# A change to a kernel

A Trainium2 kernel in Tile. Each change is traced through the code before it is run; then its result is given, and at the end why.

## The inputs

From the reference program:

~~~python
D_MODEL = 1024
BATCH = 1
SEQ = 256
DEPTH = 2
GRID_W = 64
CTX_LEN = 256
CONV_DIM = 512
CONV_WIDTH = 31
NA_HEADS = 8
NA_HEAD_DIM = 64
NA_DIM = NA_HEADS * NA_HEAD_DIM
NA_KH_MAX = 8
NA_KW = 16
C_HEADS = 16
C_KV_HEADS = 4
C_GROUP = C_HEADS // C_KV_HEADS
C_HEAD_DIM = 64
C_WINDOW = 128
C_BLOCK = 128
ROPE_BASE = 10000.0
N_GROUPS = 4
EXPERTS_PER_GROUP = 4
N_EXPERTS = N_GROUPS * EXPERTS_PER_GROUP
TOP_K = 2
D_EXPERT = 256
LN_EPS = 1e-5
NEG_INF = -1e30
kernel_name = 'hybrid_conv_natten_swa_hmoe_dit'
_drawn_inputs = setup_inputs
def setup_inputs(seed: int = 0) -> dict:
    key = jax.random.key(seed)
    ks = iter(jax.random.split(key, 32))
    f32 = jnp.float32
    n_even = (DEPTH + 1) // 2
    n_odd = DEPTH // 2
    beta = (8.0 * DEPTH) ** -0.25
    ab_cols = 2 * CONV_DIM + 3 * NA_DIM
    gqa_cols = (C_HEADS + 2 * C_KV_HEADS) * C_HEAD_DIM
    def nrm(shape, scale):
        return jax.random.normal(next(ks), shape, f32) * scale
    return {
        'x': nrm((BATCH, SEQ, D_MODEL), 1.0),
        'c': nrm((BATCH, D_MODEL), 1.0),
        'ctx': nrm((BATCH, CTX_LEN, D_MODEL), 1.0),
        'c_ctx': nrm((D_MODEL,), 1.0),
        'ada_w': nrm((DEPTH, D_MODEL, 6 * D_MODEL), 0.5 * D_MODEL ** -0.5),
        'ada_b': nrm((DEPTH, 6 * D_MODEL), 0.02),
        'ln_g': 1.0 + nrm((DEPTH, 2, D_MODEL), 0.02),
        'ln_b': nrm((DEPTH, 2, D_MODEL), 0.02),
        'ab_w_in': nrm((n_even, D_MODEL, ab_cols), D_MODEL ** -0.5),
        'ab_b_in': nrm((n_even, ab_cols), 0.02),
        'conv_w': nrm((n_even, CONV_WIDTH, CONV_DIM), CONV_WIDTH ** -0.5),
        'conv_b': nrm((n_even, CONV_DIM), 0.02),
        'conv_ln_g': 1.0 + nrm((n_even, CONV_DIM), 0.02),
        'conv_ln_b': nrm((n_even, CONV_DIM), 0.02),
        'na_rpb': nrm((n_even, NA_HEADS, 2 * NA_KH_MAX - 1, 2 * NA_KW - 1), 0.1),
        'ab_w_out': nrm((n_even, CONV_DIM + NA_DIM, D_MODEL), beta * (CONV_DIM + NA_DIM) ** -0.5),
        'ab_b_out': nrm((n_even, D_MODEL), 0.02),
        'gqa_w_in': nrm((n_odd, D_MODEL, gqa_cols), D_MODEL ** -0.5),
        'gqa_sink': nrm((n_odd, C_HEADS), 0.5),
        'gqa_w_out': nrm((n_odd, C_HEADS * C_HEAD_DIM, D_MODEL), beta * (C_HEADS * C_HEAD_DIM) ** -0.5),
        'router_group': nrm((DEPTH, D_MODEL, N_GROUPS), D_MODEL ** -0.5),
        'router_expert': nrm((DEPTH, D_MODEL, N_EXPERTS), D_MODEL ** -0.5),
        'exp_w_gate': nrm((DEPTH, N_EXPERTS, D_MODEL, D_EXPERT), D_MODEL ** -0.5),
        'exp_w_up': nrm((DEPTH, N_EXPERTS, D_MODEL, D_EXPERT), D_MODEL ** -0.5),
        'exp_w_down': nrm((DEPTH, N_EXPERTS, D_EXPERT, D_MODEL), beta * D_EXPERT ** -0.5),
    }
def setup_inputs(seed=0):
    import zlib
    import numpy as np
    out = dict(_drawn_inputs(seed))
    spreads = {}
    factors = {'ctx': 5.114,
     'ada_b': 6.403,
     'ab_b_in': 8.0,
     'conv_b': 8.0,
     'conv_ln_g': 52.905,
     'conv_ln_b': 51.701,
     'na_rpb': 64.0,
     'ab_b_out': 8.0,
     'gqa_sink': 64.0}
    for name, (base, spread) in spreads.items():
        noise = np.random.default_rng([zlib.crc32(name.encode()), seed]).standard_normal(out[name].shape)
        drawn = base * np.exp(spread * noise) if base else spread * noise
        out[name] = jnp.asarray(drawn.astype(out[name].dtype))
    for name, factor in factors.items():
        out[name] = (out[name] * factor).astype(out[name].dtype)
    return out
~~~

## The kernel

This version passes the check below. Parts that the changes do not touch are left out, as marked.

~~~python
from contextlib import ExitStack, contextmanager
from itertools import chain
import numpy as np
import concourse.bass as bass
import concourse.bacc as bacc
import concourse.tile as tile
from concourse import mybir
from concourse.bass_utils import run_bass_kernel_spmd
F32 = mybir.dt.float32
F32R = mybir.dt.float32r
BF = mybir.dt.bfloat16
I32 = mybir.dt.int32
# ... lines 13 to 44 left out
UNITS = [[0, 1, 2, 3], [4], [5], [6, 7], [8, 9], [10, 10, 11, 12], [13, 14, 15, 15]]
KEEP = 4, 5
# ... lines 47 to 56 left out
def order(tasks, room, done, busy, look):
    room = {k: [0.] * n for k, n in room.items()}
    left = {k: len(t[2]) for k, t in tasks.items()}
    after = {}
# ... lines 61 to 63 left out
    end, ready, out = {}, {k: 0. for k, n in left.items() if not n}, []
    def finish(k, e):
        end[k] = e
# ... lines 67 to 78 left out
    while ready:
        c = []
        for k, r in ready.items():
            e, _, _, takes, _, rank = tasks[k]
            if all(room[x] for x in takes):
                c.append((max([r, busy[e]] + [room[x][0] for x in takes]), rank, k))
        t, _, k = min(c)
        e = tasks[k][0]
        t, _, k = min((x for x in c if tasks[x[2]][0] == e and x[0] <= t + look.get(e, 0)), key=lambda x: (x[1], x[0]))
# ... lines 88 to 102 left out
def plan1():
    o, n, N, R = {}, 0, len(UNITS), RANK1
# ... lines 105 to 110 left out
    at = {}
    for x, c in ORDER1:
        at[x, c] = n
# ... lines 114 to 161 left out
def plan0():
    o, n, N, R = {}, 0, len(UNITS0), RANK0
# ... lines 164 to 169 left out
    at = {}
    for x, c in ORDER0:
        at[x, c] = n
# ... lines 173 to 181 left out
    for u, e in enumerate(UNITS0):
# ... lines 183 to 196 left out
        add("m5", (u,), [("DVE", 1.1, [late, ("act", u, 1), ("turn", u, 2) if u >= N - TAIL0 else None] + [("base", i, 1) for i in range(4)], ["y"] if u < N - TAIL0 else [], [])], b + 12)
        for f in range(2):
            add("down", (u, f), [("PE", 1.8, [("hT", u, 1), ("down", u, 0, 0) if f else None] +
                                  [("dma", at[x, 2], 0) for x in experts(e)], ["mm"], [("raw", m)] if f else []),
                                 ("DVE", .6, [("m5", u, 0)], [], [("mm", 1)])], b + 14 + f)
        if u < N - TAIL0:
            add("scatter", (u,), [("POOL", 1., [("down", u, 1, 1)], [], [])], b + 16)
            add("put", (u,), [("DMA", 1.5, [("scatter", u, 0)], [], [("y", 1)])], b - 100)
    for u in range(N - TAIL0, N):
        add("turn", (u,), [("DVE", 1.8, [("late", 3, 0), ("mm", N - 2, 1 + 2 * (u - N + TAIL0), 0), ("scatter", N - 1 - TAIL0, 0) if u == N - 1 else None], ["raw"], []), ("PE", 1.8, [], ["mm"], []),
                           ("ACT", .5, [], [], [("mm", 1)])], u * 12 - 18)
    for t in range(4):
        add("loads", (t,), [("L", .1, [("put", N - 1 - TAIL0, 0), ("loads", t - 1, 0) if t else None, ("mm", N - 1, 1, 0), ("down", N - 2, 1, 0)], ["raw"], []),
                            ("DMA", 2.91, [], [], []), ("L", .1, [], [], [])], N * 12 - 20 + t)
# ... lines 211 to 214 left out
    room = dict(raw=13, P0=1, P1=1, mm=4, tp=2, xg=3, X=3, sl=2, y=3)
    busy = {"PE": 0., "ACT": 0., "DVE": 1., "POOL": .7, "DMA": 0., "SP": 0., "L": 0., "": 0.}
    return [k[:-1] for k in order(o, room, done, busy, LOOK0)]
class Kern:
    def __init__(self, ctx, tc, d, out):
        self.tc, self.nc, self.d, self.out = tc, tc.nc, d, out
        self.C = ctx.enter_context(tc.tile_pool(name="consts", bufs=1))
# ... lines 222 to 225 left out
        self.free = [(raw, f"w{i}", 1 << 30) for i in range(NRAW)]
        self.big = ctx.enter_context(tc.tile_pool(name="big", bufs=1))
        self.ps = ctx.enter_context(tc.tile_pool(name="ps", bufs=1, space=PS))
        self.dram = ctx.enter_context(tc.tile_pool(name="dram", bufs=1, space=DR))
        ctx.enter_context(tc.manual_schedule())
        self.tiles = {}
        self.issued = 0
        self.after = {}
# ... lines 234 to 239 left out
        self.W = None
    @contextmanager
    def mixer(self):
        with self.tc.tile_pool(name="hl", bufs=1) as self.hl:
# ... lines 244 to 250 left out
        self.W = old
    def pump(self):
        while self.issued < min(len(self.stream), self.limit):
            r = next((r for r in self.free if self.issued < r[2]), None)
# ... lines 255 to 262 left out
            else:
# ... lines 264 to 266 left out
                self.halves.append((a[:, 1], b[:, 1]))
# ... lines 268 to 277 left out
    def lend(self, end, *areas):
        self.free += [(self.big, f"x{i}", end) for i in areas]
        self.lent = True
        self.pump()
    def lend_parts(self, end, *names):
        self.free += [(self.wsp, x, end) for x in names]
# ... lines 284 to 286 left out
        self.free = [r for r in self.free if r[0] is self.raw]
# ... lines 288 to 293 left out
        t, self.held = self.tiles.pop(min(self.tiles) if i is None else i)
        return t
    def release(self, held=None):
        held = held or self.held
        if self.lent or held[0] is self.raw:
            self.free.append(held)
# ... lines 300 to 315 left out
    def split_steps(self, n):
        w, held = self.take(), self.held
        h, l = self.part("wh"), self.part("wl")
        for i in range(n):
# ... lines 320 to 322 left out
            if i == n - 1:
                self.wq.append((h, l))
# ... lines 325 to 334 left out
    def tp(self):
        return self.ps.tile([128, 512], F32, name="tp", bufs=2)
    def pv(self):
        return self.ps.tile([128, 512], F32, name="pv", bufs=1)
    def aux(self):
        return self.ps.tile([128, 512], F32, name="aux", bufs=1)
# ... lines 341 to 344 left out
    def rowload(self, pool, name, src, n, bufs=1):
# ... lines 346 to 348 left out
    def load_consts(self):
# ... lines 350 to 361 left out
        self.adat, last = P.tile([128, 4, 512], F32, name="adar"), P.tile([128, 512], F32, name="ada4")
# ... lines 363 to 379 left out
    def ada_all(self):
        nc = self.nc
        for l in range(2):
            for g in range(3):
                p = self.aux()
# ... lines 385 to 395 left out
    def ada_done(self, l, g, rows):
        nc = self.nc
        t = self.aux()
# ... lines 399 to 415 left out
    def ada(self, n):
        for _ in range(n):
            self.ada_flush()
            next(self.adag, None)
# ... lines 420 to 423 left out
    def bcast_mod(self, o, g, j0, c, bank=None, add=None, halves=(0, 1)):
        nc = self.nc
        for h in halves:
            p = self.row_mod((bank or self.pv)(), g, j0, c, h)
# ... lines 428 to 453 left out
        self.nc.scalar.activation(self.C.tile([128, 1], F32, name="tab"), self.ident[:, 0:1], f)
    def transposes(self, src, k0, p=None):
        p = self.tp() if p is None else p
# ... lines 457 to 466 left out
    def inproj0(self, M, bo):
        nc, d, W = self.nc, self.d, self.W
# ... lines 469 to 471 left out
        uh = self.hl.tile([128, 8, 512], F32R, name="H")
        ul = self.hl.tile([128, 8, 512], F32R, name="L")
# ... lines 474 to 485 left out
        w, held = self.take(), self.held
# ... lines 487 to 506 left out
        acc = self.area(0, [4, 2, 256])
        qT = M.tile([128, 4, 512], F32, name="qT")
        v = M.tile([128, 4, 512], F32, name="v")
        def conv(i):
            def tap(t):
                src, w = hp[:, i, :, t:t + 256], cw[:, i, t:t + 1]
                if t == 0:
                    nc.vector.tensor_scalar(acc[:, i], src, w, cbv[:, 0, i:i + 1], op0=OP.mult, op1=OP.add)
                else:
                    nc.vector.scalar_tensor_tensor(acc[:, i], src, w, acc[:, i], op0=OP.mult, op1=OP.add)
            for t in range(31):
                self.bgq.append(lambda t=t: tap(t))
# ... lines 519 to 534 left out
        for c in range(8):
            w = parts[c]
            p = [self.mm(), self.mm()]
            for kt in range(8):
                for s in range(2):
                    sl = slice(kt * 256 + s * 128, kt * 256 + s * 128 + 128)
                    self.mm3(p[s], (w[0][:, sl], w[1][:, sl]), (uh[:, kt], ul[:, kt]), kt == 0, kt == 7)
# ... lines 542 to 552 left out
            parts.append(self.split())
            self.bg(TAPS_IN[c])
        pv = [self.mm() for _ in range(4)]
        for half in range(2):
            w = parts[8 + half]
            for t in range(4):
                for k in range(4):
                    kt = half * 4 + k
                    sl, ts = slice(k * 512, k * 512 + 512), slice(t * 128, t * 128 + 128)
                    self.mm3(pv[t], (uh[:, kt, ts], ul[:, kt, ts]), (w[0][:, sl], w[1][:, sl]), kt == 0, kt == 7)
            self.ada(ADA_IN[8 + half])
            self.bg(TAPS_IN[8 + half])
        for t in range(4):
            nc.scalar.copy(v[:, t, :], pv[t])
        return qT, kT, v, acc
    def attend(self, jobs, scores, vap, out, pa=None, sinks=None, hook=None):
        nc, W = self.nc, self.W
        S, P, T, R = {}, {}, {}, {}
# ... lines 571 to 591 left out
        def flip(i):
            nk = jobs[i][2]
            t = self.tp()
# ... lines 595 to 599 left out
        def pv(j):
            nk = jobs[j][2]
            po = self.pv()
            for k in range(nk // 128):
                for s in range(2):
                    nc.tensor.matmul(po[64 * s:64 * s + 64, :128], vap(jobs[j + s], k),
                                     T[j + s][:, k * 128:(k + 1) * 128], start=(k == 0),
                                     stop=(k == nk // 128 - 1), skip_group_check=True)
            del T[j], T[j + 1]
            return lambda: out(jobs[j], po)
        for i in range(n + 5):
# ... lines 611 to 621 left out
            if i % 2 and 0 <= i - 5 < n:
                done = pv(i - 5)
# ... lines 624 to 627 left out
    def attn0(self, M, bo, qT, kT, v, acc):
        nc, d, W = self.nc, self.d, self.W
        cath = self.hl.tile([128, 8, 512], F32R, name="H")
        catl = self.hl.tile([128, 8, 512], F32R, name="L")
# ... lines 632 to 634 left out
        def load_rp():
            hp = len(rp)
            rp.append(ra[:, hp % 2])
# ... lines 638 to 643 left out
        def scores(j):
# ... lines 645 to 648 left out
            if h % 2 == 0:
                both.extend(self.mm() for _ in range(2))
# ... lines 651 to 665 left out
        def hook(i):
            if i in WO_AT0:
                wo.append(self.split_steps(8))
            while i % 2 == 0 and wo and next(wo[0], self) is self:
                wo.pop(0)
            self.bg(TAPS_AT[i] if i < len(TAPS_AT) else 0)
            for _ in range(CONV_AT.count(i)):
                next(ln)
            if i % 2 == 1 and i // 2 < 16:
                self.ada(ADA_AT[i // 2])
            if i > 32:
                banks.append(self.mm())
# ... lines 678 to 683 left out
        def cstats(t):
            p = self.tp()
            for i in range(4):
                nc.tensor.transpose(p[:, i * 128:(i + 1) * 128], acc[:, i, t // 2, t % 2 * 128:t % 2 * 128 + 128],
# ... lines 688 to 694 left out
        def conv_ln():
# ... lines 696 to 704 left out
            for i in range(4):
                p = self.tp()
# ... lines 707 to 712 left out
        for t in range(4):
            self.bgq.append(lambda t=t: cstats(t))
        ln = conv_ln()
        self.attend(jobs, scores, vap, out, pa, hook=hook)
        assert not self.bgq
        return cath, catl, ln, banks
    def outproj(self, l, cath, catl, tiles, order, base, hook=None, bias=None, banks=None):
        nc, T = self.nc, len(tiles)
        st, ends = {}, {}
# ... lines 722 to 726 left out
        def prod(p, t, g, w, ks, start, stop):
            col = tiles[t][0]
            for k in ks:
                kt, sl = 4 * g + k, slice(k * 512, k * 512 + 512)
                self.mm3(p, (cath[:, kt, col:col + 128], catl[:, kt, col:col + 128]), (w[0][:, sl], w[1][:, sl]),
                         bias is None and start and k == 0, stop and k == 3, bias is not None)
        def end(t, h, ps):
            r = self.nt(tiles[t][1])
            s = r[:, h * 512:h * 512 + 512]
            o = base(t, h, ps)
            yield
            if l:
                nc.vector.tensor_tensor(s, s, o, op=OP.add)
            else:
                nc.vector.scalar_tensor_tensor(s, s, ALPHA, o, op0=OP.mult, op1=OP.add)
            yield
            if h == 0:
                st[t] = self.C.tile([128, 2, 6], F32, name="bst", bufs=4)
            nc.vector.bn_stats(st[t][:, h], s)
            if h == 0:
                return
            rs = self.ln_rs(st[t])
            next(rs)
            yield
            next(rs)
            yield
            rs = next(rs)
            yield
            nc.scalar.activation(r[:, :512], r[:, :512], AF.Identity, scale=rs[:, 0:1], bias=rs[:, 1:2])
            nc.vector.tensor_scalar(r[:, 512:], r[:, 512:], rs[:, 0:1], rs[:, 1:2], op0=OP.mult, op1=OP.add)
        if l:
            *steps, td, lg = self.tokens1()
        p = banks or [bank(0) for _ in range(T)]
        for n, g in enumerate(order[:2]):
            w = self.wq.pop(0)
            for t in range(T):
# ... lines 763 to 765 left out
                if n:
                    for _ in end(t, 0, p[t]):
                        pass
            if n == 0:
                self.wq.append(self.split())
                self.wq.append(self.split(bufs=[self.area(i, [2048], F32R) for i in ((0, 1) if l else (0, 2))], low=l == 0))
        name = {x: f"{x}{i}" for x, i in self.turn.items()}
        if l == 0:
            *steps, td, lg = self.tokens(tiles)
# ... lines 775 to 782 left out
        for t in range(T):
# ... lines 784 to 797 left out
            ends = end(t, 1, p)
            next(ends)
            if l == 0 and t:
                b = back(t - 1)
                next(b)
                if t == T - 1:
                    next(b)
                    next(ends)
                    next(b)
                    for _ in ends:
                        pass
                for _ in b:
                    pass
            for _ in ends:
                pass
            if l == 0 and t == T - 2:
                next(choose)
        if l:
            assert self.issued == self.at1[LENT1]
            self.free.append((self.hl, "H1", self.issued + 1))
        self.lend(len(self.stream) if l else self.end0 + 2, 0, 1 if l else 2)
        if l:
# ... lines 820 to 822 left out
            return td, lg
# ... lines 824 to 826 left out
        next(choose)
        for _ in back(T - 1):
# ... lines 829 to 834 left out
        return td, lg
    def affine(self, l):
        nc = self.nc
        gb = self.C.tile([128, 2, 8, 2], F32, name="gbt")
        g = self.lnc[:, l, 0, 0][:, :, None].to_broadcast([128, 8, 2])
        b = self.lnc[:, l, 0, 1][:, :, None].to_broadcast([128, 8, 2])
        nc.vector.tensor_tensor(gb[:, 0], self.mods[l][:, 4], g, op=OP.mult)
        nc.vector.tensor_tensor(gb[:, 1], self.mods[l][:, 4], b, op=OP.mult)
        nc.vector.tensor_tensor(gb[:, 1], gb[:, 1], self.mods[l][:, 3], op=OP.add)
        return gb
# ... lines 845 to 851 left out
    def tokens1(self):
        nc, W, P = self.nc, self.W, self.nc.gpsimd
        gb = self.affine(1)
        lg = self.C.tile([128, 2, 20], F32, name="lg")
        R = W.tile([128, 512], F32, name="pexp", bufs=5)
        R, self.lgt = R[:, :256].rearrange("p (k n) -> p k n", k=8), R[:, 256:].rearrange("p (t n) -> p t n", t=2)
        nc.vector.tensor_tensor(R, self.rout[:, 1], gb[:, 0, :, 1:2].to_broadcast([128, 8, 32]), op=OP.mult)
        td = [[], []]
        q = self.pv()
        self.logits(q, self.rout[:, 1], lambda kt: gb[:, 1, kt, 1:2])
# ... lines 862 to 868 left out
        def token(E, t, h):
            n = self.nt(2 + t)
            s = slice(h * 512, h * 512 + 512)
            x[t, h] = self.C.tile([128, 512], F32, name=("rope", "ada4")[h]) if t else W.tile([128, 512], F32, name="pexp", bufs=5)
# ... lines 873 to 885 left out
        def high(t, h):
            s = slice(h * 512, h * 512 + 512)
            nc.scalar.copy(td[0][t][:, s], x[t, h])
        def low(t, h):
            s = slice(h * 512, h * 512 + 512)
            nc.vector.tensor_tensor(td[1][t][:, s], x[t, h], td[0][t][:, s].bitcast(F32), op=OP.subtract)
        def first():
# ... lines 893 to 897 left out
            q.append(self.pv())
            logits(0)
            self.m5p = [self.row_mod(self.mm(), 4, 2, 1, h) for h in range(2)]
        def second():
            w = whole(0)
            next(w)
            p = turn(1)
            hl = [self.C.tile([128, 2, 1024], F32R, name=n) for n in ("N0", "adar")]
            for a, y in zip(td, hl):
# ... lines 907 to 911 left out
            next(w)
# ... lines 913 to 916 left out
            q.append(self.aux())
# ... lines 918 to 927 left out
        return first, second, td, lg
# ... lines 929 to 942 left out
    def tokens(self, tiles):
        nc, C = self.nc, self.C
        l, T = 0, 4
        gb = self.affine(0)
        lg = C.tile([128, T, 20], F32, name="lg")
        tT = self.part("wh").bitcast(F32).rearrange("p (a k n) -> p a k n", a=2, k=8)
        td = self.dram.tile([T * 128, 1024], F32, name="td")
        tr = self.part("wl").bitcast(F32).rearrange("p (a n) -> p a n", a=2)
        choose = self.choose(lg, T, [2, 3, 4])
        def forward(t):
            col, row, c = tiles[t]
            n = self.nt(row)
            for h in range(2):
                p = self.transposes(n, 4 * h)
                for k in range(4):
                    kt = 4 * h + k
                    o, i = tT[:, t % 2, kt], p[:, k * 128:(k + 1) * 128]
                    if h:
                        nc.scalar.activation(o, i, AF.Identity, bias=gb[:, 1, kt, c:c + 1], scale=gb[:, 0, kt, c:c + 1])
                    else:
                        nc.vector.tensor_scalar(o, i, gb[:, 0, kt, c:c + 1], gb[:, 1, kt, c:c + 1],
                                                op0=OP.mult, op1=OP.add)
        def back(t):
            x = tT[:, t % 2]
            p = self.pv()
# ... lines 968 to 986 left out
            if t == T - 1:
                next(choose)
            if t != T - 2:
                copies()
            (nc.scalar if t == T - 1 else nc.gpsimd).dma_start(td[t * 128:(t + 1) * 128, :], tt)
        return forward, back, choose, td, lg
    def small(self, name, shape, dt=F32):
        return self.C.tile([128] + shape, dt, name=f"r{name}")
    def choose(self, lg, T, ends):
# ... lines 996 to 999 left out
        for j in ends:
            B, S = 5 * (j - i), [128, j - i, 4, 4]
# ... lines 1002 to 1019 left out
    def front(self, lg, O, M, T):
        nc, V, tl = self.nc, self.nc.vector, self.small
        pr = self.pv()
# ... lines 1023 to 1032 left out
        R = pr[:, :T * 16].rearrange("p (t e) -> p t e", e=16)
# ... lines 1034 to 1055 left out
        return R, pr[:, 128:144], lambda: next(weights)
# ... lines 1057 to 1066 left out
        V.tensor_tensor(c2, by(key, 0), by(key, 1), op=OP.is_gt)
        V.reduce_sum(posn, c2, axis=AX.X)
        V.tensor_tensor(c2, by(posn, 0), by(e16, 1), op=OP.is_equal)
        V.tensor_tensor(c2, c2, by(e16, 0), op=OP.mult)
# ... lines 1071 to 1089 left out
    def route(self, lg):
        nc, W, C, V = self.nc, self.W, self.C, self.nc.vector
        T, E = 4, len(UNITS0)
        N, cb = T * 128, self.cb
# ... lines 1094 to 1100 left out
        rt = dict(idx=idx, dst=dst, O=O, cs=tl("cs", [E]))
# ... lines 1102 to 1114 left out
        def table(o, n):
            p = self.tp()
# ... lines 1117 to 1122 left out
            self.slots(pis, N, idx[:, e], dst[:, e], sf[:, :, e])
# ... lines 1124 to 1128 left out
        def late():
# ... lines 1130 to 1132 left out
            _, r = nc.values_load_multi_w_load_instructions(pi[0:1, 4:16], engines=[mybir.EngineType.SP], min_val=0,
# ... lines 1134 to 1164 left out
    def slots(self, c, N, idx, dst, f):
# ... lines 1166 to 1168 left out
        V.scalar_tensor_tensor(f[:, 1], c[:, 2], float(N), f[:, 0], op0=OP.mult, op1=OP.add)
        V.scalar_tensor_tensor(f[:, 1], c[:, 3], -4.0 * N, f[:, 1], op0=OP.mult, op1=OP.add)
        V.tensor_scalar(dst, f[:, 1], 4.0 * N, None, op0=OP.add)
        return idx, dst
    def gather(self, td, idx_col):
        xg = self.W.tile([128, 1024], F32, name="xg", bufs=3)
        self.gathered = self.nc.gpsimd.indirect_dma_start(out=xg, out_offset=None, in_=td[:, :],
# ... lines 1176 to 1184 left out
    def h_t(self, h, p):
        for k in range(2):
            self.nc.tensor.transpose(p[:, k * 128:(k + 1) * 128], h[:, k * 128:(k + 1) * 128], self.ident)
        yield
        hT = self.W.tile([128, 2, 128], F32, name="hT", bufs=2)
        self.nc.scalar.copy(hT, p[:, :256].rearrange("p (k s) -> p k s", k=2))
        yield hT
    def down(self, p, hT, w, f):
# ... lines 1193 to 1199 left out
    def moe(self, td, rt, m5base, m5rows, consts):
        nc, W, V = self.nc, self.W, self.nc.vector
        S, N = 512, len(UNITS0)
# ... lines 1203 to 1216 left out
        def gather(u):
            xg[u] = self.gather(td, rt["idx"][:, u:u + 1])
# ... lines 1219 to 1229 left out
        def mm(u, k):
            if k == 0:
                P[u] = self.pv() if u % 2 else self.aux()
# ... lines 1233 to 1237 left out
        def act(u):
            hs[u] = W.tile([128, 256], F32, name="sl", bufs=2)
# ... lines 1240 to 1243 left out
        def h_t(u):
            for x in self.h_t(hs.pop(u), self.mm()):
                hT[u] = x
                yield
# ... lines 1248 to 1250 left out
        def down(u, f):
            if u == N - 1 and f == 0:
                self.first = [self.mm() for h in range(2)]
                for i in range(TAIL0 - 1):
                    self.comb(0, i, self.first)
            w, give = chunks(dw, u, 2)
            p = self.mm()
            self.down(p, hT[u], w, f)
# ... lines 1259 to 1267 left out
        def turn(u):
# ... lines 1269 to 1277 left out
            if u == N - 1:
# ... lines 1279 to 1299 left out
        def late(i):
            next(rt["late"])
            if i == len(LATE0) - 1:
                next(consts)
# ... lines 1304 to 1310 left out
        kinds = dict(gather=gather, tr=tr, mm=mm, act=act, hT=h_t, m5=rows, down=down, scatter=scatter, late=late, resid=resid, base=m5base,
                     turn=turn, loads=loads)
        run = {}
        for k in plan0():
            if k[0] in kinds:
                if k not in run:
                    run[k] = kinds[k[0]](*k[1:])
                next(run[k])
        assert not steps
        self.overflow(4, S, td, rt, m5rows)
    def scatter(self, yd, y, dst, S, st=None):
        i = self.nc.gpsimd.indirect_dma_start(out=yd[:, :], out_offset=bass.IndirectOffsetOnAxis(ap=dst, axis=0),
                                              in_=y, in_offset=None, bounds_check=2 * S - 1, oob_is_err=False)
        if st is not None:
            for o in st:
                self.tc.declare_no_dep(i.ins, o.ins, reason="rows of other tokens")
            st.append(i)
    def overflow(self, T, S, td, rt, m5rows):
        nc, tc, W, V = self.nc, self.tc, self.W, self.nc.vector
        some = nc.values_load(rt["xi"][0:1, 16:17], min_val=0, max_val=16 * T)
        with tc.If(some > 0):
            for e in range(16):
                n = nc.values_load(rt["xi"][0:1, e:e + 1], min_val=0, max_val=T)
                with tc.If(n > 0):
# ... lines 1335 to 1342 left out
                    with tc.For_i(0, n, 1):
                        V.tensor_scalar(ov, ov, -128.0, None, op0=OP.add)
                        p = self.pv()
# ... lines 1346 to 1352 left out
                        xg = self.gather(td, ix)
# ... lines 1354 to 1357 left out
                        p = self.aux()
                        for k in range(4):
                            self.gate_up(p, lambda kt: x[:, kt], ws[k // 2:k // 2 + 1], k)
                        sl = W.tile([128, 256], F32, name="sl", bufs=2)
                        nc.scalar.activation(sl, p[:, 0:256], AF.Silu)
                        V.tensor_tensor(sl, p[:, 256:512], sl, op=OP.mult)
                        *_, hT = self.h_t(sl, self.pv())
                        y = m5rows(f[:, 0])
                        for h in range(2):
                            p = self.tp()
                            self.down(p, hT, ws[2:3], h)
# ... lines 1369 to 1371 left out
                        p = self.tp()
# ... lines 1373 to 1377 left out
                        for t in range(T):
                            for h in range(2):
                                p = self.tp()
# ... lines 1381 to 1384 left out
        W, V = self.W, self.nc.vector
# ... lines 1386 to 1393 left out
    def route1(self, lg, m5):
        nc, W, V = self.nc, self.W, self.nc.vector
# ... lines 1396 to 1400 left out
        for h in range(2):
            nc.scalar.copy(m5[:, h * 512:h * 512 + 512], self.m5p[h])
# ... lines 1403 to 1424 left out
        _, r = nc.values_load_multi_w_load_instructions(pi[0:1, KEEP[1]:16], engines=[mybir.EngineType.SP], min_val=0, max_val=15)
# ... lines 1426 to 1454 left out
        tb = tl("tb", [len(UNITS), 2])
        rt = dict(slots=slots, O=O, tok=tb[:, :, 0], w=tb[:, :, 1], wt=wt)
        def table(G, u):
            p = self.tp()
# ... lines 1459 to 1465 left out
        def copy(p, u):
            V.tensor_copy(tb[:, u], p[:, 0:2])
        def rest():
            rt["Rs"], rt["xi"] = room(cb[:, C_TAB + 16:C_TAB + 32])
        rt.update(table=table, copy=copy, rest=rest)
        yield rt
    def fetch(self, td, G, kt, n):
        p = self.tp()
        for i in range(4):
            self.nc.tensor.matmul(p[:, :n], td[i // 2][i % 2][:, kt * 128:kt * 128 + 128], G[:, i % 2, :n], start=(i == 0),
                                  stop=(i == 3))
        return p[:, :n]
    def moe1(self, td, route, m5):
        nc, W, V = self.nc, self.W, self.nc.vector
        iota = self.cb[:, C_IOTA + 1:C_IOTA + 257]
        acc = [[self.mm() for f in range(2)] for t in range(2)]
        X = [self.hl.tile([128, 8, 256], F32, name="H0")]
        N = len(UNITS)
        G = {0: next(route)}
        def rows(g, kt):
            n = min(256, 128 * (N - 2 * g))
            p = self.fetch(td, G[g], kt, n)
            if (g, kt) == (1, 0):
                X.append(self.hl.tile([128, 8, 256], F32, name="H1"))
# ... lines 1490 to 1494 left out
        next(route)
        rt = next(route)
        self.table(AF.Silu)
        P, gu, hs, hT, dw, Cs, ys, gb = {}, {}, {}, {}, {}, {}, {}, []
        def mm(u, k):
            e = experts(UNITS[u])
            if k == 0:
                P[u] = self.aux()
# ... lines 1503 to 1506 left out
            if k % 2:
                for _, held in gu.pop(u).values():
                    self.release(held)
            yield
        def act(u):
            sl = W.tile([128, 256], F32, name="sl", bufs=2)
            nc.scalar.activation(sl, P[u][:, 0:256], AF.Silu)
            if u == N - 1:
                assert self.issued == len(self.stream)
                r = self.free.pop(0)
                gb.append(r[0].tile([128, 2, 1024], F32, name=r[1]))
                for i, name in enumerate(("ln_g", "ln_b")):
                    x = self.d[name][1, 1]
                    nc.sync.dma_start(gb[0][:, i], bass.AP(tensor=x.tensor, offset=x.offset, ap=[[0, 128], [1, 1024]]))
                self.table(AF.Sqrt)
            yield
            V.scalar_tensor_tensor(sl, P.pop(u)[:, 256:512], rt["w"][:, u:u + 1], sl, op0=OP.mult, op1=OP.mult)
            hs[u] = sl
            yield
        def h_t(u):
            for x in self.h_t(hs.pop(u), self.pv()):
                hT[u] = x
                yield
        def onehot(u):
            Cs[u] = W.tile([128, 256], F32R, name="C", bufs=2)
            V.tensor_scalar(Cs[u], iota, rt["tok"][:, u:u + 1], None, op0=OP.is_equal)
            yield
        def down(u, f):
            if f == 0:
                dw[u] = {x: (self.take(self.at1[x, 2]), self.held) for x in experts(UNITS[u])}
            p = self.aux() if (u, f) == (N - 1, 1) else self.pv()
            self.down(p, hT[u], [dw[u][x][0] for x in UNITS[u]], f)
            if f:
                for _, held in dw.pop(u).values():
# ... lines 1541 to 1547 stand in the diff
            nc.scalar.copy(hi, y)
            yield
            lo = W.tile([128, 512], F32R, name="yl", bufs=2)
            (V if u == N - 1 else nc.gpsimd).tensor_tensor(lo, y, hi.bitcast(F32), op=OP.subtract)
            ys[u, f] = hi, lo
            yield
        def comb(u, f):
            for i, y in enumerate(ys[u, f]):
                for t in range(2):
                    nc.tensor.matmul(acc[t][f], Cs[u][:, t * 128:t * 128 + 128], y, start=False,
                                     stop=(u == N - 1 and i == 1), skip_group_check=True)
# ... lines 1559 to 1568 left out
        def resid(i):
            s = slice(i % 2 * 512, i % 2 * 512 + 512)
            n = self.nt(2 + i // 2)[:, s]
            V.tensor_tensor(n, n, self.gb1[:, 0, s], op=OP.mult)
            yield
            V.tensor_tensor(acc[i // 2][i % 2], n, self.gb1[:, 1, s], op=OP.add)
            yield
        def lend():
            self.lend(len(self.stream), 4)
            yield
        def rest():
            rt["rest"]()
# ... lines 1581 to 1595 stand in the diff
        some = nc.values_load(rt["xi"][0:1, 16:17], min_val=0, max_val=32)
        with tc.If(some > 0):
            for e in range(16):
                n = nc.values_load(rt["xi"][0:1, e:e + 1], min_val=0, max_val=2)
                with tc.If(n > 0):
                    ws = [r[0].tile([128, 2048], F32, name=r[1]) for r in self.free[:3]]
                    for i, w in enumerate(ws):
                        nc.sync.dma_start(w, self.d["exp"][1, e, :, i * 2048:(i + 1) * 2048])
                    ov = W.tile([128, T], F32, name="ov")
# ... lines 1605 to 1607 left out
                    wk = W.tile([128, T], F32, name="ovk")
                    V.tensor_tensor(we[:, :, 1], rt["O"][:, 0, :, e], rt["wt"][:, 0], op=OP.mult)
                    V.tensor_tensor(wk, rt["O"][:, 1, :, e], rt["wt"][:, 1], op=OP.mult)
                    V.tensor_tensor(we[:, :, 1], we[:, :, 1], wk, op=OP.add)
                    with tc.For_i(0, n, 1):
                        V.tensor_scalar(ov, ov, -128.0, None, op0=OP.add)
                        G = self.C.tile([128, T, 256], F32R, name="rout")
                        for t in range(T):
                            V.tensor_scalar(G[:, t, :128], iota[:, :128], ov[:, t:t + 1], None, op0=OP.is_equal)
# ... lines 1617 to 1636 stand in the diff
                            for k in range(2):
                                o = k * 1024 + f * 512
                                nc.tensor.matmul(p, h[:, k, :], ws[2][:, o:o + 512], start=(k == 0), stop=(k == 1))
                            y = self.C.tile([128, 512], F32, name="ada4")
                            V.tensor_tensor(y, p, m5[:, f * 512:f * 512 + 512], op=OP.mult)
# ... lines 1642 to 1648 stand in the diff
        def load(h):
            x[h] = self.W.tile([128, 2, 512], F32, name="rgb")
            for i, name in enumerate(("ln_g", "ln_b")):
                a = self.d[name][l, 0, h * 512:h * 512 + 512]
                (nc.scalar if h else nc.gpsimd).dma_start(x[h][:, i], bass.AP(tensor=a.tensor, offset=a.offset, ap=[[0, 128], [1, 512]]))
        def step(h, row, first):
            if first:
                nc.gpsimd.tensor_scalar(x[h], x[h], ALPHA, 0.0, op0=OP.mult, op1=OP.add)
            n = self.nt(row)[:, h * 512:h * 512 + 512]
# ... lines 1658 to 1660 left out
        for h in range(2):
            o += [lambda h=h, i=i, row=r: step(h, row, i == 0) for i, (_, r, _) in enumerate(tiles)]
            if h == 0:
                o.append(lambda: load(1))
        return o
    def join_load(self, yd, t):
        if t == 0:
            self.zs = {}
        self.zs[t] = z, _ = self.borrow()
# ... lines 1670 to 1679 left out
    def comb(self, t, i, p):
        y, c, _ = list(self.last.values())[i]
# ... lines 1682 to 1686 left out
        n, (z, held) = self.nt(t), self.zs.pop(t)
# ... lines 1688 to 1690 left out
        nc, C = self.nc, self.C
# ... lines 1692 to 1702 left out
    def u1(self, wt):
        nc, W = self.nc, self.W
        self.limit = self.end1
        gb = self.C.tile([128, 2, 8, 2], F32, name="gbt")
        for i in range(2):
            v = self.lnc[:, 0, 1, i]
            nc.vector.tensor_tensor(gb[:, i], self.mods[1][:, 1], v[:, :, None].to_broadcast([128, 8, 2]), op=OP.mult)
        nc.vector.tensor_tensor(gb[:, 1], gb[:, 1], self.mods[1][:, 0], op=OP.add)
        self.uh, self.ul = ([self.hl.tile([128, 4, 512], F32R, name=f"{x}{i}") for i in range(2)] for x in "HL")
        def sums(t):
# ... lines 1713 to 1718 left out
            next(rs)
# ... lines 1720 to 1724 left out
        def half(t, h):
# ... lines 1726 to 1728 left out
            for k in range(4):
                kt = 4 * h + k
                q, a, b = p[:, k * 128:(k + 1) * 128], gb[:, 0, kt, c:c + 1], gb[:, 1, kt, c:c + 1]
# ... lines 1732 to 1744 left out
        def comb(t, p):
            ps[t] = p
            for i in range(TAIL0):
                self.comb(t, i, p)
        ps = {0: self.comb(0, TAIL0 - 1, self.first)}
        comb(1, [self.mm(), self.mm()])
        comb(2, [self.pv(), self.aux()])
# ... lines 1752 to 1759 left out
        self.wq.append(self.split(pool=True))
        lo = []
        for t in range(4):
            a, b = half(t, 0), half(t, 1)
            next(a)
            if t < 3:
                rs = sums(t + 1)
            next(a)
            if t < 3:
                norm(t + 1, rs)
            if t:
                next(lo.pop())
            if t < 2:
                self.join_second(t + 2, wt)
            next(b)
            next(b)
            if t == 0:
                comb(3, [self.mm(), self.mm()])
            next(a)
            lo.append(b)
            if t == 3:
                next(b)
            if t:
                yield t - 1
        for *_, held in self.last.values():
            self.release(held)
        yield 3
        for held in self.held1:
            self.release(held)
    def inproj1(self, u1):
        nc, W, d = self.nc, self.W, self.d
# ... lines 1791 to 1794 left out
        def rope(dst, src, t2=None):
            p = self.tp()
# ... lines 1797 to 1804 left out
        for t in u1:
# ... lines 1806 to 1808 left out
            for kt in range(8):
                sl = slice(kt * 256, kt * 256 + 256)
                self.mm3(p[:, :256], (uh[kt // 4][:, kt % 4, ts], ul[kt // 4][:, kt % 4, ts]), (w[0][:, sl], w[1][:, sl]),
                         kt == 0, kt == 7)
            nc.scalar.copy(v[:, t, :], p[:, :256])
        def proj(w, off, s):
            p = self.mm()
            for kt in range(8):
                sl = slice(kt * 256 + off, kt * 256 + off + 128)
                self.mm3(p[:, :s.stop - s.start], (w[0][:, sl], w[1][:, sl]), (uh[kt // 4][:, kt % 4, s], ul[kt // 4][:, kt % 4, s]),
# ... lines 1819 to 1848 left out
        for h in range(2):
            hs = slice(h * 512, h * 512 + 512)
            gb = self.nt(h).rearrange("p (i n) -> p i n", i=2)
            for i, name in enumerate(("ln_g", "ln_b")):
                a = d[name][0, 1, hs]
                nc.scalar.dma_start(gb[:, i], bass.AP(tensor=a.tensor, offset=a.offset, ap=[[0, 128], [1, 512]]))
            steps.append(lambda gb=gb: nc.gpsimd.tensor_scalar(gb, gb, ALPHA, 0.0, op0=OP.mult, op1=OP.add))
            for row in (2, 3):
                n = self.nt(row)[:, hs]
                for x, op in ((gb[:, 0], OP.mult), (gb[:, 1], OP.add)):
                    steps.append(lambda n=n, x=x, op=op: nc.gpsimd.tensor_tensor(n, n, x, op=op))
        pend, ends = None, []
        for c in range(5):
# ... lines 1862 to 1864 left out
            for e in range(2):
# ... lines 1866 to 1886 left out
                else:
                    ends.append(q_finish(i, s, r, t2))
        assert not steps
        return q2, kh, kl, v, chain(*ends)
    def attn1(self, q2, kh, kl, v, ends, m2):
        nc, W, d = self.nc, self.W, self.d
        cath, catl = (self.hl.tile([128, 8, 256], F32R, name=f"H{i}") for i in range(2))
        self.free += [(self.hl, f"L{i}", len(self.stream)) for i in range(2)]
# ... lines 1895 to 1914 left out
        def hook(i):
            if i >= Q_AT:
                next(ends, None)
            if i == 22:
                self.rows1 = [W.tile([128, 1024], F32, name=n) for n in ("gm", "bm")]
            if i in WO_AT:
                wo.append(self.split_steps(8))
            while wo and next(wo[0], self) is self:
# ... lines 1923 to 1925 left out
            if i >= 22:
                self.ada_flush()
                g, r = self.rows1
                for o, a, j, k in ((m2, 3, 0, 22), (g, 4, 0, 26), (r, 3, 2, 30)):
                    if i in (k, k + 2):
                        self.bcast_mod(o, a, j, 1, self.aux, 1.0 if o is g else None, [(i - k) // 2])
        self.attend(jobs, scores, vap, out, None, sinks=lambda j: (snk[:, j[1]:j[1] + 1], sng[:, j[1]:j[1] + 1]), hook=hook)
        return cath, catl
    def mix0(self):
        nc, d, V = self.nc, self.d, self.nc.vector
        with self.phase("m0") as M:
# ... lines 1937 to 1939 left out
            with self.phase("m0a"):
                cath, catl, ln, banks = self.attn0(M, bo, *a)
                self.nts = [self.C.tile([128, 2, 1024], F32, name=f"N{i}") for i in range(2)]
# ... lines 1943 to 1949 left out
                def hook(n, t):
                    if n == 0:
                        next(ln)
# ... lines 1953 to 1959 left out
                    if n == 0 and t in (0, 1):
                        for h in range(2):
                            self.bcast_mod(m2[:, t], 1, 0, t, self.tp if h else None, halves=(h,))
# ... lines 1963 to 1980 left out
    def run(self):
# ... lines 1982 to 1985 left out
        def exp0(base):
# ... lines 1987 to 1991 left out
            for e, c in ORDER0:
                self.at0[e, c] = base + len(o)
                o.append(chunk(e, c))
            return o
        def exp1(base):
# ... lines 1997 to 2001 left out
            for e, c in ORDER1:
                self.at1[e, c] = base + len(o)
                o.append(chunk(e, c))
# ... lines 2005 to 2007 left out
        for i in range(10):
            st += ada[na:na + ADA_IN[i]]
            if i < 8:
                st.append(d["w0"][i + 2])
            na += ADA_IN[i]
        wo = [d["wo0"][i] for i in (1, 0, 2, 3)]
        for i in range(32):
            if i in WO_AT0:
                st.append(wo.pop(0))
# ... lines 2017 to 2028 left out
        for i in range(32):
            if i in WO_AT:
                st.append(wo.pop(0))
# ... lines 2032 to 2042 left out
        with self.mixer():
            td, lg = self.mix0()
        with self.phase("e0") as W:
# ... lines 2046 to 2049 left out
            next(consts)
# ... lines 2051 to 2066 left out
            self.moe(td, rt, m5base, m5rows, consts)
            self.table(AF.Sqrt)
            w, held = self.take(), self.held
            b = [self.borrow(F32R, False) for _ in range(2)]
            (hi, lo), self.held1 = (t for t, _ in b), [r for _, r in b]
# ... lines 2072 to 2076 left out
            self.recall()
        with self.mixer():
            td, lg = self.mix1()
            with self.phase("e1") as W:
                m51 = W.tile([128, 1024], F32, name="m50")
                acc, rt, gb = self.moe1(td, self.route1(lg, m51), m51)
                st = W.tile([128, 2, 2, 6], F32, name="st")
                def stats():
                    for f in range(2):
# ... lines 2086 to 2092 stand in the diff
                V.tensor_scalar(rs[:, 0], mv[:, :, 1], EPS, None, op0=OP.add)
                nc.scalar.activation(rs[:, 0], rs[:, 0], AF.Sqrt)
                def centre(t, f):
                    s = slice(f * 512, f * 512 + 512)
                    V.scalar_tensor_tensor(self.nt(2 + t)[:, s], acc[t][f], mv[:, t, 0:1], gb[:, 0, s], op0=OP.subtract, op1=OP.mult)
                def norm(t, f):
                    s = slice(f * 512, f * 512 + 512)
                    n = self.nt(2 + t)[:, s]
                    V.scalar_tensor_tensor(n, n, rs[:, 0, t:t + 1], gb[:, 1, s], op0=OP.mult, op1=OP.add)
# ... lines 2102 to 2108 left out
                nc.scalar.activation(n, acc[0][0], AF.Identity, scale=rs[:, 0, 0:1], bias=rs[:, 1, 0:1])
                nc.gpsimd.tensor_tensor(n, n, gb[:, 0, 0:512], op=OP.mult)
                nc.gpsimd.tensor_tensor(n, n, gb[:, 1, 0:512], op=OP.add)
# ... lines 2112 to 2177 left out
def kernel(**inputs):
# ... lines 2179 to 2206 left out
    with tile.TileContext(nc) as tc, ExitStack() as ctx:
        Kern(ctx, tc, d, out).run()
    return run_bass_kernel_spmd(nc, [ins], core_ids=[0]).results[0]["out"]
~~~

## The check

Each version is built for the chip and then run in the instruction-level simulator with its race detector on. The run must end, and the outputs must be finite and agree with the reference within bounds. A version can fail by a data race, a semaphore race, a deadlock, NaN or inf, wrong values, a read of memory that it has not written, or a refusal by the build. The simulator fills memory that was never written with NaN and refuses most reads of bytes that still belong to an earlier tile. Tile gives a tile its slot at its first write; tiles of one tag take their slots in the order in which the code first writes them, while other ready work may be reordered; a deadlock over slots is found when the kernel is built.

## Change 1, to the kernel above

~~~diff
--- before.py
+++ after.py
@@ -1541,7 +1541,10 @@
                     self.release(held)
                 del hT[u]
             yield
-            y = self.C.tile([128, 512], F32, name="ada4")
+            if (u, f) == (N - 1, 1):
+                y = self.hl.tile([128, 8, 256], F32, name="H0")[:, 0:2].rearrange("p k n -> p (k n)")
+            else:
+                y = self.C.tile([128, 512], F32, name="ada4")
             V.tensor_tensor(y, p, m5[:, f * 512:f * 512 + 512], op=OP.mult)
             yield
             hi = W.tile([128, 512], F32R, name="yh", bufs=2)
@@ -1581,15 +1584,27 @@
             yield
         kinds = dict(mm=mm, act=act, hT=h_t, C=onehot, down=down, comb=comb, slots=slots, table=table, rows=rows, rest=rest,
                      resid=resid, lend=lend)
-        run = {}
+        run, tail = {}, []
         for k in plan1():
             if k[0] in kinds:
                 if k not in run:
                     run[k] = kinds[k[0]](*k[1:])
-                next(run[k])
-        gb = gb[0]
-        return acc, rt, gb
-    def overflow1(self, td, rt, m5, acc, end):
+                if k[0] in ("down", "comb") and k[1] == N - 1:
+                    tail.append(k)
+                else:
+                    next(run[k])
+        ends = [run["down", N - 1, f] for f in range(2)]
+        for x in ends:
+            next(x)
+        self.overflow1(td, rt, m5, acc)
+        for _ in range(3):
+            for x in ends:
+                next(x)
+        for f in range(2):
+            next(run["comb", N - 1, f])
+        assert len(tail) == 10
+        return acc, rt, gb[0]
+    def overflow1(self, td, rt, m5, acc):
         nc, tc, W, V = self.nc, self.tc, self.W, self.nc.vector
         T = 2
         iota = self.cb[:, C_IOTA:C_IOTA + 256]
@@ -1617,20 +1632,20 @@
                         X = self.hl.tile([128, 8, 256], F32, name="H0")
                         for kt in range(8):
                             (nc.scalar.copy if kt % 2 else V.tensor_copy)(X[:, kt, :128], self.fetch(td, G, kt, 128))
-                        tb = self.pv()
+                        tb = self.tp()
                         for t in range(T):
                             nc.tensor.matmul(tb[:, 0:2], G[:, t, :128].bitcast(F32), we[:, t], start=(t == 0), stop=(t == T - 1))
                         tw = W.tile([128, 2], F32, name="ovt")
                         V.tensor_copy(tw, tb[:, 0:2])
-                        p = self.aux()
+                        p = self.tp()
                         for kt in range(8):
                             k = (kt % 4) * 512
                             nc.tensor.matmul(p, X[:, kt, :128], ws[kt // 4][:, k:k + 512], start=(kt == 0), stop=(kt == 7))
                         sl = W.tile([128, 256], F32, name="sl", bufs=2)
                         nc.scalar.activation(sl, p[:, 0:256], AF.Silu)
                         V.scalar_tensor_tensor(sl, p[:, 256:512], tw[:, 1:2], sl, op0=OP.mult, op1=OP.mult)
-                        *_, h = self.h_t(sl, self.pv())
-                        C = W.tile([128, 256], F32R, name="C", bufs=2).bitcast(F32)
+                        *_, h = self.h_t(sl, self.tp())
+                        C = W.tile([128, 256], F32R, name="Co").bitcast(F32)
                         V.tensor_scalar(C, self.cb[:, C_IOTA + 1:C_IOTA + 257], tw[:, 0:1], None, op0=OP.is_equal)
                         for f in range(2):
                             p = self.tp()
@@ -1642,7 +1657,6 @@
                             for t in range(T):
                                 nc.tensor.matmul(acc[t][f], C[:, t * 128:t * 128 + 128], y, start=False, stop=True,
                                                  skip_group_check=True)
-            end()
     def resid(self, l, tiles):
         nc = self.nc
         x = {}
@@ -2086,7 +2100,6 @@
                         for t in range(2):
                             V.bn_stats(st[:, t, f], acc[t][f])
                 stats()
-                self.overflow1(td, rt, m51, acc, stats)
                 mv, rs = (W.tile([128, 2, 2], F32, name=n) for n in ("mv", "rs"))
                 for t in range(2):
                     V.bn_aggr(mv[:, t], st[:, t])
~~~

### Trace

1. The hunks, in order.
- Hunk 1, `down` in `moe1`: for `(u, f) == (N - 1, 1)`, `y` becomes a [128, 512] view of a new `hl` tile of tag `H0`. Every other call keeps `ada4`.
- Hunk 2, the plan loop: `down` and `comb` steps of unit N-1 are held back. Then come one step of each `down`, `overflow1`, three rounds of steps, and two `comb` calls. PSUM tags `pv`, `aux` and `mm` (`acc`) are touched.
- Hunk 3, `overflow1`: `pv` and `aux` are replaced by `tp` three times, and tag `C` (bufs=2) by a new tag `Co` (F32R, bitcast to F32).
- Hunk 4: `end()` is removed.
- Hunk 5: the call of `overflow1` after `stats()` is removed.

2. Step counts. `UNITS` has 7 entries, so N = 7 and the held unit is u = 6. `down` has four yields: after the matmuls, after `y`, after `hi`, after `lo`. Two f values give 8 steps, and two `comb` steps give 10, which agrees with `assert len(tail) == 10`. The new code calls `next` 1 + 3 = 4 times on each `down` generator and once on each `comb`. The end of `comb` (1559 on) and `plan1` are left out, but the old loop called `next` on `comb` at least once, so one call is safe. `run[k]` is created before the branch, so the keys exist.

3. Are the inputs of the held steps ready? `hT[6]` and `Cs[6]` come from `hT` and `C` steps that still run inside the loop. `down(6,0)` takes `dw[6]`, and `down(6,1)` uses it, releases it and deletes `hT[6]`. The order f = 0 then f = 1 is kept by `ends`. `self.release(held)` appends to `self.free` before `overflow1` reads `self.free[:3]`, so the three weight areas are there as before.

4. PSUM held across the `If`. `down(6,0)` writes `p = self.pv()` and `down(6,1)` writes `p = self.aux()`, both bufs=1. Their readers, `V.tensor_tensor(y, p, m5...)`, now come after the block. A `pv` or `aux` request inside the block would wait on a reader that stands after it. The printed body now uses only `self.tp()`: `tb`, `p`, `h_t(sl, self.tp())`, `fetch` and the `down` product. Lines 1605 to 1607 are left out. The earlier `aux` tile `P[6]` is read by `act(6)`, and the earlier `pv` tile by the `hT` copy, both inside the plan loop. Banks: mm 4 + tp 2 + pv 1 + aux 1 = 8, unchanged.

5. `tp` rotation inside one trip, bufs=2. `fetch` makes eight tiles, each read by its copy into `X`. `tb` is read by `V.tensor_copy(tw, ...)`. The gate/up `p` is written by eight matmuls and read by Silu and the `scalar_tensor_tensor`. The `h_t` tile takes the other slot and is read by the copy to `hT`. The `down` product for f = 0 needs the gate/up tile free, and its readers precede it in program order. At most two are live and every reader precedes the second following write, so no cycle forms. Each group starts with `start=True` in its own bank.

6. SBUF tags live across the block. `Cs[6]` (tag `C`) is read by `comb(6, f)` after the block, and the body now writes `Co`, so `C` is not requested inside. For tag `hT` (bufs=2), `hT[6]` is last read by the matmuls of `down(6,1)`, before the block. For tag `sl`, `hs[6]` is read by the transposes of `h_t(6)`. For tag `ada4`, the `y` of unit 5 is read by `hi` and `lo` steps in the loop, and the body's `y` is read by its own matmuls. `gb[0]` was popped from `self.free` in `act`, so `ws` cannot name it. None of these holds a slot that the body needs.

7. `Co`: 256 × 4 = 1024 bytes more per partition in pool `e1`. The total cannot be formed from the printed lines, so the sum is skipped. `V.tensor_scalar(C, ...)` writes all 256 columns before the matmul reads `C[:, t*128:t*128+128]` for t = 0, 1. Both matmul operands are F32 in SBUF.

8. The interleaved tail, by hand. Round 1: `y0` in `ada4`, `y1` in `H0`. Round 2: `hi0`, `hi1` in `yh` (bufs=2). Round 3: `lo0`, `lo1` in `yl` (bufs=2), on VectorE since u = N-1. Would one `ada4` slot deadlock? `y1` would need `lo0` to finish, which is traced later; the `H0` branch removes that need. The two `yh` and two `yl` slots were last read by `comb(5, f)`, traced in the loop, so both are free for f = 0 and f = 1.

9. The `H0` view. `[:, 0:2]` of [128, 8, 256] is 512 contiguous floats per partition. `V.tensor_tensor` writes all 512, and `nc.scalar.copy(hi, y)` and the subtract read the same 512, so no unwritten byte is read. The last holders of `H0` before it are `X[0]`, read by `mm` steps of the loop, and the body's `X`, read by the gate/up matmuls in the block. Both end before `y1` is traced. The op has one PSUM input and one SBUF input, which fits the limit that the Trainium skill (PSUM — Partial Sum Buffer) sets of one PSUM tensor input per VectorE instruction.

10. Accumulation order. The body adds into `acc[t][f]` with `start=False`, and `comb(6, f)` now follows with `start=False`. The same page states that a first matmul clears the written-bits and that the last flag has no effect, so the `stop=True` of the body leaves the bits set. The `start=True` matmuls on `tp`, `pv` and `aux` clear other banks only. `resid` and `comb(0..5)` precede the block in the loop. What `comb(6, f)` adds is the same with the overflow taken or skipped.

11. The removed `end()`. It recomputed `bn_stats` after overflow additions. `stats()` now runs after `moe1` returns, so after the block and after `comb(6, 1)`; its reads of `acc` follow those writes through the tile's access history. `rt["xi"]` is written by the `rest` step in the loop, before `values_load`. No explicit wait is removed.

12. Weighing. No certain fault appears: slots, written bytes and accumulation all close on printed lines. The riskiest new access is the read of the `pv` and `aux` tiles after the `If`, closed by the three changes to `self.tp()`; next is the `H0` view, closed by the full write in `V.tensor_tensor(y, p, ...)`. What remains possible is a build refusal from 1024 more bytes, or a slot request in lines 1605 to 1607. The version is expected to pass.

Verdict before the run: it passes the check (chance of passing: 80 in 100).

### Result

The version passed the check. It also gave the right result on a Trainium2 chip.

## Why change 1 passed

A near version deadlocked:

~~~text
DeadlockException: Deadlock detected!
Tile C_9358 (needed by I-9241, BassTileConditionalBlock from kernel.py::1612) is waiting for a slot of tag 'C' (without tag= or offset=, a tile's tag is its name) of pool 'e1' (bufs=2); only 1 of that tag's slots is held (by C_9118), but this control-flow block can't start until as many are free as its body uses.
If the tiles on a line above must be live at the same time, raise bufs= for their tag or give some of them another tag.
  line 2220, in kernel: with tile.TileContext(nc) as tc, ExitStack() as ctx:
~~~

From that version to this one:

~~~diff
--- before.py
+++ after.py
@@ -1646,5 +1646,5 @@
                         V.scalar_tensor_tensor(sl, p[:, 256:512], tw[:, 1:2], sl, op0=OP.mult, op1=OP.mult)
                         *_, h = self.h_t(sl, self.tp())
-                        C = W.tile([128, 256], F32R, name="C", bufs=2).bitcast(F32)
+                        C = W.tile([128, 256], F32R, name="Co").bitcast(F32)
                         V.tensor_scalar(C, self.cb[:, C_IOTA + 1:C_IOTA + 257], tw[:, 0:1], None, op0=OP.is_equal)
                         for f in range(2):
~~~

The change places the `tc.If(some > 0)` block of `overflow1` between the first writes and the last reads of unit 6's tiles, so a tag with a tile live across the block that the body does not itself access must still have as many free slots as the body uses for tiles of its own; a tag that the body does not request is safe. The rule comes from the message, not from a skill page: a control-flow block "can't start until as many are free as its body uses".

`Cs[6]`, written in `onehot` under `name="C", bufs=2`, is read by `comb(6, f)`, which now follows the block. In the near version the body still asked for tag `C`. One slot was held by C_9118, which is `Cs[6]`, the only tile of that tag outside the block that is read after it; the block I-9241 waited for a slot for C_9358 although only 1 of 2 was held, and the holder's reader stands behind the block. The line `C = W.tile([128, 256], F32R, name="Co").bitcast(F32)` gives the body a tag that nothing outside holds.

The same `name="C", bufs=2` line stood in the original passing kernel. There `overflow1` was called after `moe1` returned, so every `comb` had been traced and both slots could be freed first.

The three changes to `self.tp()` serve the same rule for the `pv` and `aux` tiles that `down(6, 0)` and `down(6, 1)` hold across the block; no run of a version without them is shown.

The trace in hindsight. Step 6 decided it: `Cs[6]` is read after the block and "the body now writes `Co`". The trace did not state that one held slot of two already blocks the block, and step 12 ranked `pv`, `aux` and `H0` as riskiest, omitting `C`. Steps 3, 4, 6, 8, 9, 10 and 11 rested on the left-out `plan1` for which steps precede the block, and step 2 on the left-out end of `comb`. The pass settles the 1024 extra bytes and the unseen slot requests; the chip run gave the right result.

To carry over. When a Tile `If` block is moved between a tile's first write and its last read, list every tag live across the block and check that the body requests none of them, or that as many of the tag's slots are free as the body uses; here a `bufs=2` tag with only one slot held still deadlocked.
